# Layered trunk of gated feed-forward blocks, recurrent mixer and final norm

A Trainium2 kernel in Tile, and a series of changes to it. Each change is traced through the code, then its result is given.

The kernel keeps the activations feature-major in `xT` and splits the fp32 operands of its large weight products into a high and a low F32R part, so that each of these products is three matmuls accumulated in PSUM. In `ffn`, the first 256 hidden columns use plain projections; each later block of 512 runs through `gated`, a seven-product Winograd scheme whose left operands come from `xh`, `xl` and the sums built by `combine`. Weights arrive by DMA into the `half` and `raw` tiles, ScalarE and VectorE split them into `whi` and `wlo`, TensorE multiplies, and `contraction` adds the down projection back into `xT`. The blocks are Python generators advanced step by step, so one block's loads overlap the previous block's contraction. Tracked dependencies and the limited slots of each tag order the work outside the `manual_schedule` block; priorities choose only among ready work.

## The inputs

The reference program's inputs, by name, type and shape:

~~~text
x: float32 [1, 512, 1024]
ffn1_norm: float32 [2, 1024]
ffn1_w_gate: float32 [2, 1024, 2816]
ffn1_w_up: float32 [2, 1024, 2816]
ffn1_w_down: float32 [2, 2816, 1024]
mix_norm: float32 [2, 1024]
w_in: float32 [2, 1024, 6168]
w_out: float32 [2, 2048, 1024]
mlstm_conv_w: float32 [2, 4, 1024]
mlstm_conv_b: float32 [2, 1024]
mlstm_gate_b: float32 [2, 8]
mlstm_norm: float32 [2, 512]
ssd_conv_w: float32 [2, 4, 2048]
ssd_conv_b: float32 [2, 2048]
ssd_dt_bias: float32 [2, 16]
ssd_a_log: float32 [2, 16]
ssd_d: float32 [2, 16]
ssd_norm: float32 [2, 1024]
cm_conv_w: float32 [2, 31, 512]
cm_conv_b: float32 [2, 512]
cm_ln_g: float32 [2, 512]
cm_ln_b: float32 [2, 512]
ffn2_norm: float32 [2, 1024]
ffn2_w_gate: float32 [2, 1024, 2816]
ffn2_w_up: float32 [2, 1024, 2816]
ffn2_w_down: float32 [2, 2816, 1024]
final_norm: float32 [1024]
~~~

## The kernel

This version passes the check below. Parts that the changes do not touch are left out, as marked.

~~~python
from itertools import chain
from contextlib import ExitStack, contextmanager
import concourse.bass as bass
import concourse.tile as tile
from concourse import mybir
from concourse._compat import with_exitstack
from concourse.masks import make_identity
F32 = mybir.dt.float32
F32R = mybir.dt.float32r
AF = mybir.ActivationFunctionType
ALU = mybir.AluOpType
PSUM = bass.MemoryType.PSUM
DRAM = bass.MemoryType.DRAM
P = 128
S = 512
D = 1024
KT = D // P
NCH = S // P
MH = 4
SH = 16
SG = 4
CK = 31
RMS_EPS = 1e-6
LN_EPS = 1e-5
NEG = -1e30
C_Q, C_K, C_V, C_O, C_I = 0, 512, 1024, 1536, 2048
C_Z, C_XS, C_B, C_C, C_DT, C_GA, C_GB = 2056, 3080, 4104, 4616, 5128, 5144, 5656
LATE = 3000
EARLY = 100
AFTER = 40
SOON = 200
@with_exitstack
def trunk(ctx: ExitStack, tc: tile.TileContext, I: dict, out: bass.AP):
# ... lines 34 to 37 left out
    const = ctx.enter_context(tc.tile_pool(name="const", bufs=1))
    wp = ctx.enter_context(tc.tile_pool(name="wp", bufs=1))
    ap_ = ctx.enter_context(tc.tile_pool(name="ap", bufs=1))
    tp = ctx.enter_context(tc.tile_pool(name="tp", bufs=1))
    class Phase:
        @contextmanager
        def __call__(self, name):
            with tc.tile_pool(name=name, bufs=1) as self.pool:
                yield
        def tile(self, *args, **kwargs):
            return self.pool.tile(*args, **kwargs)
    mp_ = Phase()
    dr = ctx.enter_context(tc.tile_pool(name="dr", bufs=1, space=DRAM))
    ps_p = ctx.enter_context(tc.tile_pool(name="ps_p", bufs=4, space=PSUM))
    ps_m = ctx.enter_context(tc.tile_pool(name="ps_m", bufs=4, space=PSUM))
    def pacc():
        return ps_p.tile([P, S], F32, tag="acc", name="pacc")
    def pmix():
        return ps_m.tile([P, S], F32, tag="mix", name="pmix")
    def tmp():
        return tp.tile([P, S], F32, tag="t", name="tmp", bufs=6)
    def atile():
        return ap_.tile([P, S], F32R, tag="a", name="atile", bufs=12)
    def mtile():
        return mp_.tile([P, S], F32, tag="m", name="mtile", bufs=9)
    ident = const.tile([P, P], F32, name="ident")
    make_identity(nc, ident)
    ones = const.tile([P, P], F32, name="ones")
    nc.vector.memset(ones, 1.0)
    tri = const.tile([P, P], F32, name="tri")
    nc.gpsimd.affine_select(tri, ones, pattern=[[1, P]], base=0, channel_multiplier=-1,
                            compare_op=ALU.is_ge, fill=0.0)
    xT = [const.tile([P, S], F32, name=f"xT{k}") for k in range(KT)]
    xh = [const.tile([P, S], F32R, name=f"xh{k}") for k in range(KT)]
    xl = [const.tile([P, S], F32R, name=f"xl{k}") for k in range(KT)]
    upads = [const.tile([P, S + CK - 1], F32, name=f"upad{i}") for i in range(2)]
    for t in upads:
        nc.gpsimd.memset(t[:, 0:CK - 1], 0.0)
    eps_r = const.tile([P, 1], F32, name="eps_r")
    nc.vector.memset(eps_r, RMS_EPS)
    eps_l = const.tile([P, 1], F32, name="eps_l")
    nc.vector.memset(eps_l, LN_EPS)
    @contextmanager
    def shifted(n):
        before = tc.cur_priority
        tc.cur_priority = before + n
        yield
        tc.cur_priority = before
    def columns(name, items, bufs=1, eng=nc.gpsimd):
        st = tp.tile([P, P], F32, tag="pst", name="pst", bufs=1)
        n = 0
        off = []
        for src in items:
            v = src.rearrange("(n p) -> n p", p=P)
            off.append(n)
            eng.dma_start(st[n:n + v.shape[0], :], v)
            n += v.shape[0]
        yield
        col = const.tile([P, n], F32, tag=name, name=name, bufs=bufs)
# ... lines 97 to 100 left out
    def flat(a):
        return a.rearrange("w c -> (w c)")
    early = [0]
    def stream(src, nk, n):
        with shifted(-early[0]):
            raw = wp.tile([P, 2048], F32, tag="raw", name="raw", bufs=3)
            v = raw[:, :nk * n].rearrange("p (k n) -> p k n", n=n)
            k0 = c0 = 0
            for s in src if isinstance(src, list) else [src]:
                k, w = s.shape[1:]
                nc.sync.dma_start(v[:, k0:k0 + k, c0:c0 + w], s)
                k0, c0 = (k0, c0 + w) if k == nk else (k0 + k, c0)
        return v
    def half():
        return mp_.tile([P, 1024], F32, tag="half", name="half", bufs=6)
    def halves(src):
        out = []
        for j in range(2):
            with shifted(-early[0]):
                v = half().rearrange("p (k n) -> p k n", n=512)
                nc.sync.dma_start(v, src[:, 2 * j:2 * j + 2, :])
                out.append(v)
        return out
    def split_w(v):
        with shifted(-early[0]):
            nk, n = v.shape[1], v.shape[2]
            hi = wp.tile([P, 1024], F32R, tag="whi", name="whi", bufs=3)
            lo = wp.tile([P, 1024], F32R, tag="wlo", name="wlo", bufs=3)
            hv = hi[:, :nk * n].rearrange("p (k n) -> p k n", n=n)
            lv = lo[:, :nk * n].rearrange("p (k n) -> p k n", n=n)
            nc.scalar.copy(hv, v)
            nc.vector.tensor_tensor(lv, v, hv.bitcast(F32), op=sub)
        return hv, lv
    def split_a(src):
        h, lo = atile(), atile()
        nc.scalar.copy(h, src)
        nc.vector.tensor_tensor(lo, src, h.bitcast(F32), op=sub)
        return h, lo
    def mm3(ps, terms, start=True, stop=True):
        n = len(terms)
        for k, (wh, wl, ah, al) in enumerate(terms):
            nc.tensor.matmul(ps, wh, ah, start=start and k == 0, stop=False)
            nc.tensor.matmul(ps, wh, al, start=False, stop=False)
            nc.tensor.matmul(ps, wl, ah, start=False, stop=stop and k == n - 1)
    def proj(v, m):
        hv, lv = split_w(v[:, :, m * P:(m + 1) * P])
        ps = pacc()
        mm3(ps, [(hv[:, k, :], lv[:, k, :], xh[k], xl[k]) for k in range(KT)])
        return ps
    def rstd_cols(ps, n, eps, r=None):
        if r is None:
            r = tp.tile([P, NCH], F32, tag="rc", name="rc", bufs=4)
        nc.scalar.activation(r, ps, AF.Sqrt, bias=eps, scale=1.0 / n)
        nc.vector.reciprocal(r, r)
        return r
    def rows(r):
        ps = pmix()
        for c in range(NCH):
            nc.tensor.transpose(ps[:, c * P:(c + 1) * P], r[:, c:c + 1].to_broadcast([P, P]), ident)
        return ps
    def stat(s, n, eps, r=None):
        ps = pmix()
        for c in range(NCH):
            nc.tensor.matmul(ps[:, c:c + 1], s[:, c * P:(c + 1) * P], ones[:, 0:1], start=True, stop=True)
        return rstd_cols(ps[:, 0:NCH], n, eps, r)
    class Norm:
        def __init__(self, gcol):
            self.g = gcol
            self.sums = None
            self.ss = tp.tile([P, S], F32, tag="ss", name="ss", bufs=1)
        def prep(self, k):
            self.split(k)
            self.square(k)
        def split(self, k, src=None):
            src = xT[k] if src is None else src
            nc.scalar.activation(xh[k], src, AF.Copy, scale=self.g[:, k:k + 1])
            nc.vector.scalar_tensor_tensor(xl[k], src, self.g[:, k:k + 1], xh[k].bitcast(F32), op0=mul, op1=sub)
        def square(self, k):
            if k == 0:
                nc.scalar.activation(self.ss, xT[k], AF.Square)
            else:
                sq = tmp()
                nc.scalar.activation(sq, xT[k], AF.Square)
                nc.vector.tensor_tensor(self.ss, self.ss, sq, op=add)
        def finish(self):
            self.R = tp.tile([P, S], F32, tag="R", name="R", bufs=1)
            with shifted(AFTER):
                self.r = tp.tile([P, NCH], F32, tag="nr", name="nr", bufs=2)
                stat(self.ss, D, eps_r, self.r) if self.sums is None else rstd_cols(self.sums, D, eps_r, self.r)
                nc.scalar.copy(self.R, rows(self.r))
            return self
        def combine(self):
            self.comb = []
            for k in range(KT // 2):
                lo = mp_.tile([P, 1024], F32R, tag="c", name="clo", bufs=8)
                hi = mp_.tile([P, 1024], F32R, tag="c", name="chi", bufs=8)
                g1, g2 = tmp(), tmp()
                nc.vector.tensor_scalar(g1, xT[k], self.g[:, k:k + 1], None, op0=mul)
                nc.vector.tensor_scalar(g2, xT[k + 4], self.g[:, k + 4:k + 5], None, op0=mul)
                a, b, c, d = g1[:, 0:256], g1[:, 256:512], g2[:, 0:256], g2[:, 256:512]
                t = half()
                a5, a6, a7, a3 = [t[:, i * 256:(i + 1) * 256] for i in range(4)]
                nc.vector.tensor_tensor(a5, d, b, op=sub)
                nc.vector.scalar_tensor_tensor(a6, a5, -1.0, a, op0=mul, op1=sub)
                nc.vector.tensor_tensor(a7, a, b, op=sub)
                nc.vector.scalar_tensor_tensor(a3, a6, -1.0, c, op0=mul, op1=sub)
                nc.scalar.copy(hi, t)
                nc.vector.tensor_tensor(lo, t, hi.bitcast(F32), op=sub)
                self.comb.append((hi, lo))
        def left(self, name, k, t):
            if name in ("11", "12", "22"):
                c = (name[0] == "2") * 256 + t * P
                k += (name[1] == "2") * 4
                return xh[k][:, c:c + P], xl[k][:, c:c + P]
            c = ("5", "6", "7", "3").index(name) * 256 + t * P
            return [v[:, c:c + P] for v in self.comb[k]]
        def apply(self):
            for k in range(KT):
                t = atile().bitcast(F32)
                nc.vector.scalar_tensor_tensor(t, xT[k], self.g[:, k:k + 1], self.R, op0=mul, op1=mul)
                nc.scalar.copy(xh[k], t)
                nc.vector.tensor_tensor(xl[k], t, xh[k].bitcast(F32), op=sub)
    def contract(acts, wrows, scale, nxt):
        for _ in contraction(acts, wrows, scale, nxt):
            pass
    def contraction(acts, wrows, scale, nxt):
        nk = len(acts)
        per = 2048 // nk // (2 * P) * 2 * P
        step = 1024 // nk // P * P
        for o in range(0, D, per):
            v = stream([w[:, o:o + per].rearrange("(k p) d -> p k d", p=P) for w in wrows], nk, per)
            for q in range(0, per, step):
                hv, lv = split_w(v[:, :, q:q + step])
                tiles = [[(hv[:, k, m * P:(m + 1) * P], lv[:, k, m * P:(m + 1) * P], *acts[k]) for k in range(nk)]
                         for m in range(step // P)]
                pss = []
                if o + q == 0:
                    pss = [pacc() for _ in tiles[0:2]]
                    for part in (slice(0, max(nk - 2, 1)), slice(max(nk - 2, 1), nk)):
                        for ps, terms in zip(pss, tiles):
                            mm3(ps, terms[part], part.start == 0, part.stop == nk)
                for m, terms in enumerate(tiles):
                    d = (o + q) // P + m
                    if m < len(pss):
                        ps = pss[m]
                    else:
                        ps = pacc()
                        mm3(ps, terms)
                    with shifted(-SOON):
                        if scale == 1.0:
                            nc.vector.tensor_tensor(xT[d], ps, xT[d], op=add)
                        else:
                            nc.vector.scalar_tensor_tensor(xT[d], ps, scale, xT[d], op0=mul, op1=add)
                    if nxt is not None:
                        nxt.prep(d)
                    if d % 2:
                        yield
    def gated(nrm, wg, wu, c0, acts):
        g1 = halves(wg[:, 0:4, c0:c0 + 512])
        def product(left, right, ps, start=True):
            for _ in product_halves(left, right, ps, start):
                pass
        def product_halves(left, right, ps, start=True):
            more = dict(skip_group_check=not start)
            split = [split_w(v) for v in right]
            order = ((0, 0), (0, 1), (1, 0), (1, 1)) if left != "22" else ((0, 0), (1, 0), (0, 1), (1, 1))
            for n, (j, t) in enumerate(order):
                    if n == 2:
                        yield
                    hv, lv = split[j]
                    for i in range(2):
                        k = 2 * j + i
                        ah, al = nrm.left(left, k, t)
                        nc.tensor.matmul(ps[t], ah, hv[:, i, :], start=start and k == 0, stop=False, **more)
                        nc.tensor.matmul(ps[t], ah, lv[:, i, :], start=False, stop=False, **more)
                        nc.tensor.matmul(ps[t], al, hv[:, i, :], start=False, stop=k == 3, **more)
        def plus(a, b):
            with shifted(-early[0]):
                for j, v in enumerate(a):
                    nc.gpsimd.dma_start(v, b[:, 2 * j:2 * j + 2, :], accum_op=add)
        r = nrm.r
        two = range(2)
        A = [pacc() for _ in two]
        first = product_halves("11", g1, A)
        yield next(first)
        dg2, du1, du2 = wg[:, 4:8, c0:c0 + 512], wu[:, 0:4, c0:c0 + 512], wu[:, 4:8, c0:c0 + 512]
        g2 = stream(dg2, 4, 512)
        g2 = [g2[:, 0:2, :], g2[:, 2:4, :]]
        for _ in first:
            pass
        plus(g1, du1)
        u1 = halves(du1)
        plus(u1, du2)
        u2 = halves(du2)
        u = [mp_.tile([P, S], F32, tag="u", name="u", bufs=3) for _ in two]
        with shifted(-SOON):
            for t in two:
                nc.scalar.copy(u[t], A[t])
        yield
        product("12", g2, A, start=False)
        gate = [tmp() for _ in two]
        with shifted(-SOON):
            for t in two:
                nc.scalar.activation(gate[t], A[t], AF.Silu, scale=r[:, t:t + 1])
        C = [pacc() for _ in two]
        product("5", g1, C)
        plus(g1, du2)
        B = [pmix() for _ in two]
        product("6", g1, B)
        plus(g1, dg2)
        w = [tmp() for _ in two]
        with shifted(-SOON):
            for t in two:
                nc.vector.tensor_tensor(u[t], B[t], u[t], op=add)
                nc.vector.tensor_tensor(w[t], C[t], u[t], op=add)
        E = [pacc() for _ in two]
        product("7", u1, E)
        with shifted(-SOON):
            for t in two:
                nc.vector.tensor_tensor(w[t], E[t], w[t], op=add)
        product("3", u2, C, start=False)
        act = [tmp() for _ in two] + w
        with shifted(-SOON):
            for t in two:
                nc.vector.tensor_tensor(act[t], C[t], u[t], op=add)
                nc.vector.scalar_tensor_tensor(act[t], act[t], r[:, t:t + 1], gate[t], op0=mul, op1=mul)
        product("22", g1, E, start=False)
        with shifted(-SOON):
            for t in two:
                nc.vector.tensor_tensor(u[t], E[t], u[t], op=add)
                nc.scalar.activation(u[t], u[t], AF.Silu, scale=r[:, 2 + t:3 + t])
                nc.vector.scalar_tensor_tensor(w[t], w[t], r[:, 2 + t:3 + t], u[t], op0=mul, op1=mul)
        yield
        for m in range(4):
            ps = pmix()
            for c in range(NCH):
                nc.tensor.transpose(ps[:, c * P:(c + 1) * P], act[c][:, m * P:(m + 1) * P], ident)
            with shifted(-SOON):
                acts.append(split_a(ps))
        yield
    def ffn(nrm, wg, wu, wd, nxt, side=iter(()), pair=None, ready=(), final=None):
        ready = list(ready)
        wg = wg.rearrange("(k p) f -> p k f", p=P)
        wu = wu.rearrange("(k p) f -> p k f", p=P)
        blocks = [([], f) for f in range(256, dff, 512)]
        blocks = [(gated(nrm, wg, wu, f, acts), acts, f) for acts, f in blocks]
        for gi in range(len(blocks) + 1):
            last = gi == len(blocks)
            if gi == 0:
                acts, f0 = [], 0
                vg, vu = pair or [stream(w[:, :, 0:256], KT, 256) for w in (wg, wu)]
                ahead = not ready
                if ahead:
                    nrm.combine()
                for m in range(2):
                    pg, pu = ready.pop(0) if ready else (proj(vg, m), proj(vu, m))
                    a, b = tmp(), tmp()
                    with shifted(-SOON):
                        nc.vector.tensor_tensor(a, pg, nrm.R, op=mul)
                        nc.scalar.activation(a, a, AF.Silu)
                        nc.vector.tensor_tensor(b, pu, nrm.R, op=mul)
                        nc.vector.tensor_tensor(a, a, b, op=mul)
                        acts.append(split_a(a))
                early[0] = EARLY
            else:
                steps, acts, f0 = blocks[gi - 1]
                next(steps)
            if last:
                for _ in held:
                    pass
            else:
                next(blocks[gi][0])
            if gi:
                if last and final:
                    final.gather()
                next(steps)
            if gi == 0 and not ahead:
                nrm.combine()
            if not last:
                next(blocks[gi][0])
            next(side, None)
            after = nxt() if nxt and last else None
            sign = 0.5 if gi == 0 else -0.5
            if last and final:
                final.finish(acts, wd[f0:f0 + len(acts) * P, :], sign)
            else:
                held = contraction(acts, [wd[f0:f0 + len(acts) * P, :]], sign, after)
                if gi == len(blocks) - 1 and not final:
                    next(held)
                    next(held)
                else:
                    for _ in held:
                        pass
        return after
    def squares(tiles):
        s = tmp()
        nc.scalar.activation(s, tiles[0], AF.Square)
        for t in tiles[1:]:
            q = tmp()
            nc.scalar.activation(q, t, AF.Square)
            nc.vector.tensor_tensor(s, s, q, op=add)
        return s
    def mixer(l, nrm, par, nxt):
        R = nrm.R
        W = I["w_in"][l].rearrange("(k p) c -> p k c", p=P)
        WO = I["w_out"][l]
        def cols(c0, n):
            return W[:, :, c0:c0 + n]
        graw = tmp()[:, 0:KT * 24].rearrange("p (k n) -> p k n", n=24)
        nc.gpsimd.dma_start(graw[:, :, 0:8], cols(C_I, 8))
        nc.gpsimd.dma_start(graw[:, :, 8:24], cols(C_DT, 16))
        brow = mp_.tile([P, 56], F32, tag="brow", name="brow")
        dec = mp_.tile([P, 8], F32, tag="dec", name="dec")
        nc.gpsimd.dma_start(brow[:, 0:8], I["mlstm_gate_b"][l:l + 1, :].partition_broadcast(P))
        nc.gpsimd.dma_start(brow[:, 8:24], I["ssd_dt_bias"][l:l + 1, :].partition_broadcast(P))
        nc.gpsimd.dma_start(brow[:, 24:40], I["ssd_a_log"][l:l + 1, :].partition_broadcast(P))
        nc.gpsimd.dma_start(brow[:, 40:56], I["ssd_d"][l:l + 1, :].partition_broadcast(P))
        drow = brow[:, 40:56].rearrange("p (o h) -> p o h", o=1).broadcast_to([P, NCH, SH])
        sm = lambda n, nm: mp_.tile([P, n], F32, tag=nm, name=nm)
        dt = sm(64, "dt").rearrange("p (c h) -> p c h", h=SH)
        nlc = sm(64, "nlc").rearrange("p (c h) -> p c h", h=SH)
        dte = sm(64, "dte").rearrange("p (c h) -> p c h", h=SH)
        et = sm(64, "et").rearrange("p (c h) -> p c h", h=SH)
        ecs = sm(64, "ecs").rearrange("p (c h) -> p c h", h=SH)
        ssd_rows = dr.tile([SH, S], F32, tag="ssd_rows", name="ssd_rows", bufs=1)
        av = sm(16, "av").rearrange("p (c h) -> p c h", h=MH)
        en = sm(16, "en").rearrange("p (c h) -> p c h", h=MH)
        ws = sm(12, "ws").rearrange("p (c h) -> p c h", h=MH)
        mc = sm(16, "mc")[0:MH, :]
        ml_rows = dr.tile([MH, 7 * P], F32, tag="ml_rows", name="ml_rows", bufs=1)
        ml_dec = dr.tile([1, MH * 2], F32, tag="ml_dec", name="ml_dec", bufs=1)
        cs = lambda c: slice(c * P, (c + 1) * P)
        end = lambda t, c: t[:, (c + 1) * P - 1:(c + 1) * P]
        def gates():
            gw = mp_.tile([P, KT, 48], F32R, tag="gw", name="gw")
            nc.scalar.copy(gw[:, :, 0:24], graw)
            nc.vector.tensor_tensor(gw[:, :, 24:48], graw, gw[:, :, 0:24].bitcast(F32), op=sub)
            pg = pmix()
            for k in range(KT):
                nc.tensor.matmul(pg[0:48, :], gw[:, k, :], xh[k], start=k == 0, stop=False)
                nc.tensor.matmul(pg[0:48, :], gw[:, k, :], xl[k], start=False, stop=k == KT - 1)
            gs = tmp()
            nc.vector.tensor_tensor(gs[0:48, :], pg[0:48, :], R[0:48, :], op=mul)
            yield
            pt = pmix()
            for c in range(NCH):
                nc.tensor.transpose(pt[:, c * 48:(c + 1) * 48], gs[0:48, c * P:(c + 1) * P], ident[0:48, 0:48])
            scratch = tmp()
            part = lambda o, n: scratch[:, o:o + n]
            gt = part(0, 96).rearrange("p (c h) -> p c h", h=24)
            ptv = pt[:, 0:192].rearrange("p (c h) -> p c h", h=48)
            nc.vector.tensor_tensor(gt, ptv[:, :, 0:24],
                                    brow[:, 0:24].rearrange("p (o h) -> p o h", o=1).broadcast_to([P, NCH, 24]),
                                    op=add)
            nc.vector.tensor_tensor(gt, gt, ptv[:, :, 24:48], op=add)
            e = part(96, 80).rearrange("p (c h) -> p c h", h=20)
            s1 = part(176, 80).rearrange("p (c h) -> p c h", h=20)
            s2 = part(256, 80).rearrange("p (c h) -> p c h", h=20)
            lp = part(336, 80).rearrange("p (c h) -> p c h", h=20)
            arow = part(496, 16)
            with tc.issue_after(nc.scalar.activation(e, gt[:, :, 4:24], AF.Abs).ins):
                nc.scalar.activation(arow, brow[:, 24:40], AF.Exp)
            nc.scalar.activation(e, e, AF.Exp, scale=-1.0)
            nc.vector.tensor_scalar(s1, e, 2.0, None, op0=add)
            nc.vector.reciprocal(s1, s1)
            nc.vector.tensor_tensor(s1, s1, e, op=mul)
# ... lines 467 to 470 left out
            nc.vector.scalar_tensor_tensor(lp, lp, 2.0, s1, op0=add, op1=mul)
            cin = part(416, 80).rearrange("p (c h) -> p c h", h=20)
            nc.vector.scalar_tensor_tensor(cin[:, :, 0:4], gt[:, :, 4:8], 0.0, lp[:, :, 0:4], op0=mn, op1=sub)
            nc.vector.scalar_tensor_tensor(dt, gt[:, :, 8:24], 0.0, lp[:, :, 4:20], op0=mx, op1=add)
            nc.vector.scalar_tensor_tensor(cin[:, :, 4:20], dt, -1.0,
                                           arow.rearrange("p (o h) -> p o h", o=1).broadcast_to([P, NCH, SH]),
                                           op0=mul, op1=mul)
            yield
# ... lines 479 to 481 left out
            nc.tensor.matmul(pc[:, 80:160], ones, cflat, start=True, stop=True)
            lt = sm(160, "lt")
            nc.vector.tensor_copy(lt, pc[:, 0:160])
            lc = lt[:, 0:80].rearrange("p (c h) -> p c h", h=20)
            tot = lt[:, 80:160].rearrange("p (c h) -> p c h", h=20)
            lcs, tots = lc[:, :, 4:20], tot[:, :, 4:20]
            rt = sm(64, "rt").rearrange("p (h c) -> p h c", c=NCH)
            nc.vector.tensor_copy(rt, lcs.rearrange("p c h -> p h c"))
            nc.scalar.activation(ecs, lcs, AF.Exp)
# ... lines 491 to 502 left out
            yield
            ar, lr, Mx, Ar = [atile().bitcast(F32)[0:MH, :] for _ in range(4)]
            pa, pl = pmix(), pmix()
            for c in range(NCH):
                nc.tensor.transpose(pa[0:MH, c * P:(c + 1) * P], av[:, c, :], ident)
                nc.tensor.transpose(pl[0:MH, c * P:(c + 1) * P], lc[:, c, 0:4], ident)
            nc.vector.tensor_copy(ar, pa[0:MH, :])
            nc.vector.tensor_copy(lr, pl[0:MH, :])
            for c in range(NCH):
                init = NEG if c == 0 else mc[:, c - 1:c]
                nc.vector.tensor_tensor_scan(Mx[:, cs(c)], ar[:, cs(c)], ar[:, cs(c)], init, op0=mx, op1=mx)
                nc.vector.tensor_tensor(mc[:, c:c + 1], end(Mx, c), end(lr, c), op=add)
            for c in range(1, NCH):
                nc.scalar.activation(Ar[:, cs(c)], Mx[:, cs(c)], AF.Exp, scale=-1.0, bias=mc[:, c - 1:c])
            for c in range(3):
                nc.vector.tensor_tensor(mc[:, 8 + c:9 + c], end(lr, c), mc[:, c:c + 1], op=sub)
            for c in range(1, 3):
                nc.scalar.activation(mc[:, 3 + c:4 + c], mc[:, 8 + c:9 + c], AF.Exp, bias=mc[:, c - 1:c])
            nc.vector.tensor_tensor(lr, lr, Mx, op=add)
            nc.scalar.activation(lr, lr, AF.Exp, scale=-1.0)
            nc.vector.tensor_scalar(Mx, Mx, -1.0, None, op0=mul)
            for c in range(3):
                nc.scalar.activation(ar[:, cs(c)], ar[:, cs(c)], AF.Exp, bias=mc[:, 8 + c:9 + c])
            yield
            pe = pmix()
            for c in range(3):
                nc.tensor.transpose(pe[:, c * MH:(c + 1) * MH], ar[:, cs(c)], ident[0:MH, 0:MH])
            for c in range(NCH):
                nc.tensor.transpose(pe[:, 12 + c * MH:16 + c * MH], lr[:, cs(c)], ident[0:MH, 0:MH])
            nc.vector.tensor_copy(en, pe[:, 12:28].rearrange("p (c h) -> p c h", h=MH))
            nc.vector.tensor_copy(ws, pe[:, 0:12].rearrange("p (c h) -> p c h", h=MH))
            nc.scalar.dma_start(ml_rows[:, 0:S], Mx)
            nc.scalar.dma_start(ml_rows[:, S:7 * P], Ar[:, P:S])
            nc.scalar.dma_start(ml_dec.rearrange("o (h c) -> (o h) c", c=2), mc[:, 4:6])
            nc.scalar.dma_start(dec, ml_dec.partition_broadcast(P))
            yield
        def conv4(ps, w, b):
            o = mtile()
            nc.scalar.activation(o, ps, AF.Identity, scale=w[3], bias=b)
            for d in range(1, 4):
                nc.vector.scalar_tensor_tensor(o[:, d:], ps[:, 0:S - d], w[3 - d], o[:, d:], op0=mul, op1=add)
            nc.scalar.activation(o, o, AF.Silu)
            return o
# ... lines 546 to 548 left out
        def col(t, i):
            return t[:, i:i + 1]
        def ssd_conv(ps, i):
            return conv4(ps, [col(cB, oB[0] + j * 16 + i) for j in range(4)], col(cC, oC[0] + i))
        def ml_conv(ps, i):
            return conv4(ps, [col(cB, oB[1] + j * 8 + i) for j in range(4)], col(cC, oC[1] + i))
# ... lines 555 to 572 left out
        def conv31(q):
            with shifted(LATE):
              for m in range(2):
                c = 2 * q + m
                o = mp_.tile([P, S], F32, tag="cacc", name="cacc", bufs=4)
# ... lines 578 to 604 left out
        def weights(src, bias):
            rb = mp_.tile([P, S], F32, tag="rb", name="rb", bufs=4)
            nc.gpsimd.dma_start(rb, src.partition_broadcast(P))
            nc.gpsimd.affine_select(rb, rb, pattern=[[0, NCH], [1, P]], base=0, channel_multiplier=-1,
                                    compare_op=ALU.is_ge, fill=NEG)
            for c in range(NCH):
                nc.scalar.activation(rb[:, cs(c)], rb[:, cs(c)], AF.Exp, bias=bias[c])
            return rb
        def scores(kt, qt):
            ps = pmix()
            for c in range(NCH):
                nc.tensor.matmul(ps[:, cs(c)], kt[:, cs(c)], qt[:, cs(c)], start=True, stop=True)
            return ps
        def small():
            return mp_.tile([P, 3 * P + 3], F32, tag="s15", name="small", bufs=4)
        def wide():
            return mp_.tile([P, 768], F32, tag="s3", name="wide", bufs=3)
        def feature_major(srcs, gain):
            ps = pmix()
            for c, src in enumerate(srcs):
                nc.tensor.transpose(ps[:, cs(c)], src, ident)
            h, lo = atile(), atile()
            nc.scalar.activation(h, ps, AF.Copy, scale=gain)
            nc.vector.scalar_tensor_tensor(lo, ps, gain, h.bitcast(F32), op0=mul, op1=sub)
            return h, lo
        def token_major(src, scale):
            ps = pmix()
            for c in range(3):
                nc.tensor.transpose(ps[:, cs(c)], src[:, cs(c)], ident)
            o = small()
            nc.scalar.mul(o[:, 0:3 * P], ps[:, 0:3 * P], scale)
            return o
# ... lines 637 to 647 left out
        def z_proj(q):
            zs = []
            def z_done(c, ps):
                t = mtile()
                nc.scalar.activation(t, ps, AF.Silu)
                zs.append(t)
            Z.append(zs)
            return tok_proj(C_Z + q * 512, z_done)
        Z = []
        def per_head(t, c0, n, h0, nh=4):
            return t[:, c0:c0 + n, h0:h0 + nh].rearrange("p c (h o) -> p c h o", o=1).broadcast_to([P, n, nh, 64])
        def by_head(t):
            return t.rearrange("p c (h e) -> p c h e", e=64)
        def ssd_inner(g, o, z, res):
# ... lines 662 to 667 left out
            sc = mp_.tile([P, S], F32, tag="sc", name="sc", bufs=1)
# ... lines 669 to 671 left out
            xdt, xd = [mp_.tile([P, 2 * MH * (P + 1)], F32, tag="xv", name="xb", bufs=2)[:, 0:1024]
# ... lines 673 to 701 left out
            ssq = tp.tile([P, NCH], F32, tag="rc", name="ssq", bufs=4)
# ... lines 703 to 732 left out
        vt, vw, og = [], [], []
        def tok_proj(c0, done):
            pv = [pacc() for _ in range(NCH)]
            for q in range(2):
# ... lines 737 to 750 left out
        def v_done(c, ps):
            if c % 2 == 0:
                v_done.tile = mp_.tile([P, 2 * MH * (P + 1)], F32, tag="xv", name="v2", bufs=2)
# ... lines 754 to 762 left out
        def o_done(c, ps):
            t = mtile()
            nc.scalar.activation(t, ps, AF.Sigmoid)
            og.append(t)
        def head_proj(q, o):
            vq = stream(cols(C_Q + q * 256, 256), KT, 256)
            vk = stream(cols(C_K + q * 256, 256), KT, 256)
            for m in range(2):
                h = 2 * q + m
                qt = ml_conv(proj(vq, m), h)
                yield
                kt = ml_conv(proj(vk, m), 4 + h)
                o.append((qt, kt))
                yield
        def head_inner(h, qt, kt, res):
# ... lines 778 to 798 left out
            ssq = tp.tile([P, NCH], F32, tag="rc", name="ssq", bufs=4)
            sq = tmp()
            for j in range(2):
# ... lines 802 to 807 left out
                den = tp.tile([P, 2], F32, tag="den", name="den", bufs=4)
# ... lines 809 to 824 left out
        def weave(inner, fill, rate, rest=True):
            for _ in inner:
                for _ in range(rate):
                    next(fill, None)
            if not rest:
                return
            for _ in fill:
                pass
        def both(a, b):
            live = [a, b]
            while live:
                live = [g for g in live if next(g, live) is not live]
                yield
        def drain(*gens):
            for g in gens:
                for _ in g:
                    pass
        def spread(gen, steps):
            for s in steps:
                yield next(gen) if s else None
        def alternate(a, b):
            live = [a, b]
            while live:
                for g in list(live):
                    if next(g, live) is live:
                        live.remove(g)
                    else:
                        yield
        def heads(q, o, res):
            return both(head_inner(2 * q, *o[0], res), head_inner(2 * q + 1, *o[1], res))
        G = [{} for _ in range(4)]
        HP = [[], []]
# ... lines 857 to 874 left out
    class Final:
        def gather(self):
            o = [mp_.tile([P, 1024], F32, tag="c", name="fo", bufs=8) for _ in range(NCH + 1)]
            *o, self.g = [[t[:, q * S:(q + 1) * S] for q in range(2)] for t in o]
            self.o = [list(t) for t in zip(*o)]
            for q, g in enumerate(self.g):
                row = I["final_norm"][q * S:(q + 1) * S].rearrange("(o d) -> o d", o=1)
                nc.gpsimd.dma_start(g, row.partition_broadcast(P))
            for q in range(2):
                for c in range(NCH):
                    ps = pmix()
                    for m in range(4):
                        nc.tensor.transpose(ps[:, m * P:(m + 1) * P], xT[4 * q + m][:, c * P:(c + 1) * P], ident)
                    if c % 2:
                        nc.scalar.copy(self.o[q][c], ps)
                    else:
                        nc.vector.tensor_copy(self.o[q][c], ps)
        def finish(self, acts, wrows, scale):
            nk = len(acts)
            ss = tp.tile([P, 4 * NCH], F32, tag="fss", name="fss")
            ov = out.rearrange("b (c p) d -> p (b c) d", p=P)
            def mms(ps, c, k0, sp):
                hv, lv = sp
                for k in range(k0, k0 + 2):
                    ah, al = [t[:, c * P:(c + 1) * P] for t in acts[k]]
                    nc.tensor.matmul(ps, ah, hv[:, k - k0, :], start=k == 0, stop=False)
                    nc.tensor.matmul(ps, ah, lv[:, k - k0, :], start=False, stop=False)
                    nc.tensor.matmul(ps, al, hv[:, k - k0, :], start=False, stop=k == nk - 1)
            def done(ps, c, q):
                o = self.o[q][c]
                nc.vector.scalar_tensor_tensor(o, ps, scale, o, op0=mul, op1=add)
                nc.scalar.activation(tmp(), o, AF.Square, accum_out=ss[:, q * NCH + c:q * NCH + c + 1])
                self.o[q][c] = t = tmp() if q else o
                nc.vector.tensor_tensor(t, o, self.g[q], op=mul)
            def w(q):
                v = stream(wrows[:, q * S:(q + 1) * S].rearrange("(k p) d -> p k d", p=P), nk, S)
                for k in range(0, nk, 2):
                    yield k, split_w(v[:, k:k + 2, :])
            acc = [pacc(), pacc(), pacc(), pmix()]
            for k, sp in w(0):
                for c in range(NCH):
                    mms(acc[c], c, k, sp)
            sps = list(w(1))
            for c in range(NCH):
                done(acc[c], c, 0)
            for c in range(NCH):
                ps = pacc()
                for k, sp in sps:
                    mms(ps, c, k, sp)
                done(ps, c, 1)
                r = tp.tile([P, 2], F32, tag="den", name="fr", bufs=4)[:, 0:1]
                nc.vector.tensor_tensor(r, ss[:, c:c + 1], ss[:, NCH + c:NCH + c + 1], op=add)
                nc.scalar.activation(r, r, AF.Sqrt, bias=eps_r, scale=1.0 / D)
                nc.vector.reciprocal(r, r)
                nc.scalar.mul(self.o[0][c], self.o[0][c], r)
                nc.vector.tensor_scalar(self.o[1][c], self.o[1][c], r, None, op0=mul)
                for q in range(2):
                    [nc.scalar, nc.sync][q].dma_start(ov[:, c, q * S:(q + 1) * S], self.o[q][c])
    first = columns("g1", [I["ffn1_norm"][0]], eng=nc.scalar)
    next(first)
    x = I["x"].rearrange("b (c p) d -> p (b c) d", p=P)
    scope = ExitStack()
    scope.enter_context(mp_("ff0"))
    vs = [half(), half()]
    v = wp.tile([P, 2048], F32, tag="raw", name="raw", bufs=3)
    vs = [t.rearrange("p (k n) -> p k n", n=256) for t in vs + [v[:, 0:1024], v[:, 1024:2048]]]
    pair = [wp.tile([P, 2048], F32, tag="raw", name="raw", bufs=3).rearrange("p (k n) -> p k n", n=256)
            for _ in range(2)]
    def load_x(q):
        nc.sync.dma_start(vs[q], x[:, :, q * 256:(q + 1) * 256])
    def load_w(i, m):
        w = I[("ffn1_w_gate", "ffn1_w_up")[i]][0].rearrange("(k p) f -> p k f", p=P)
        nc.sync.dma_start(pair[i][:, :, m * P:(m + 1) * P], w[:, :, m * P:(m + 1) * P])
# ... lines 948 to 951 left out
    load_x(3)
    load_w(1, 0)
    load_w(0, 1)
    load_w(1, 1)
    with tc.manual_schedule(engines={mybir.EngineType.PE, mybir.EngineType.DVE, mybir.EngineType.Activation}):
        px, sp = {}, []
        ssq = tp.tile([P, NCH, 8], F32, tag="ssq0", name="ssq0")[:, :, 0:4]
        def take(q):
            for k in (2 * q, 2 * q + 1):
                px[k] = ps = pacc() if k in (4, 5, 6) else pmix()
                for c in range(NCH):
                    nc.tensor.transpose(ps[:, c * P:(c + 1) * P], vs[q][:, c, k % 2 * P:(k % 2 + 1) * P], ident)
        def keep(*ks):
            for k in ks:
                nc.vector.tensor_copy(xT[k], px[k])
        def squares0(q, *cs):
            for c in cs:
                nc.scalar.activation(tmp()[:, 0:256], vs[q][:, c, :], AF.Square, accum_out=ssq[:, c, q:q + 1])
        def products(i, ks):
            hv, lv = sp[i]
            for k in ks:
                nc.tensor.matmul(ready[i], hv[:, k, :], xh[k], start=k == 0, stop=False)
                nc.tensor.matmul(ready[i], hv[:, k, :], xl[k], start=False, stop=False)
                nc.tensor.matmul(ready[i], lv[:, k, :], xh[k], start=False, stop=k == KT - 1)
        def split_x(q):
            for k in (2 * q, 2 * q + 1):
                nrm.split(k, px[k])
        def weights0(m, i):
            sp.append(split_w(pair[i][:, :, m * P:(m + 1) * P]))
        try:
            next(first)
        except StopIteration as e:
            nrm = Norm(e.value[0])
        take(0)
        split_x(0)
# ... lines 987 to 1010 left out
        nrm.sums = tp.tile([P, NCH], F32, tag="rc", name="sums", bufs=4)
# ... lines 1012 to 1017 left out
    def load_params(l):
        par = {}
        pars.append(par)
        par["A"], _ = yield from columns("pA", [flat(I["cm_conv_w"][l])])
        par["B"] = yield from columns("pB", [flat(I["ssd_conv_w"][l]), flat(I["mlstm_conv_w"][l]), I["ffn1_norm"][l],
                                             I["mix_norm"][l], I["ffn2_norm"][l], I["mlstm_norm"][l],
                                             I["cm_conv_b"][l]], 2)
        par["C"] = yield from columns("pC", [I["ssd_conv_b"][l], I["mlstm_conv_b"][l], I["ssd_norm"][l],
                                             I["cm_ln_g"][l], I["cm_ln_b"][l]])
    def gain(l, i):
        t, off = pars[l]["B"]
        return t[:, off[i]:off[i] + KT]
# ... lines 1030 to 1047 left out
_INS = ['x', 'ffn1_norm', 'ffn1_w_gate', 'ffn1_w_up', 'ffn1_w_down', 'mix_norm', 'w_in', 'w_out',
# ... lines 1049 to 1051 left out
_OUTS = [((1, 512, 1024), 'float32')]
def kernel(**inputs):
# ... lines 1054 to 1060 left out
    for name in _INS:
        a = _np.ascontiguousarray(inputs[name])
        arrays[f"in_{name}_dram"] = a
        args[name] = nc.dram_tensor(f"in_{name}_dram", a.shape, _mybir.dt.from_np(a.dtype), kind="ExternalInput").ap()
    shape, dtype = _OUTS[0]
    out = nc.dram_tensor("out_0_dram", shape, _mybir.dt.from_np(_np.dtype(dtype)), kind="ExternalOutput").ap()
# ... lines 1067 to 1071 left out
~~~

## The check

Each version is built for the chip and then run in the instruction-level simulator with its race detector on. The run must end, and the outputs must be finite and agree with the reference within bounds. A version can fail by a data race (a PSUM bank conflict among them), a semaphore race, a deadlock, NaN or inf, wrong values, a read of memory that it has not written, or a refusal by the build. The simulator fills memory that was never written with NaN and refuses most reads of bytes that still belong to an earlier tile. Tile gives a tile its slot at its first write; tiles of one tag take their slots in the order in which the code first writes them, while other ready work may be reordered; a deadlock over slots is found when the kernel is built.

## Change 1, to the kernel above

~~~diff
--- before.py
+++ after.py
@@ -276,43 +276,41 @@
                         nc.tensor.matmul(ps[t], al, hv[:, i, :], start=False, stop=k == 3, **more)
         def plus(a, b):
             with shifted(-early[0]):
-                for j, v in enumerate(a):
-                    nc.gpsimd.dma_start(v, b[:, 2 * j:2 * j + 2, :], accum_op=add)
+                for v, w in zip(a, b):
+                    nc.vector.tensor_tensor(v, v, w, op=add)
         r = nrm.r
         two = range(2)
         A = [pacc() for _ in two]
         first = product_halves("11", g1, A)
         yield next(first)
-        dg2, du1, du2 = wg[:, 4:8, c0:c0 + 512], wu[:, 0:4, c0:c0 + 512], wu[:, 4:8, c0:c0 + 512]
-        g2 = stream(dg2, 4, 512)
+        u1 = halves(wu[:, 0:4, c0:c0 + 512])
+        g2 = stream(wg[:, 4:8, c0:c0 + 512], 4, 512)
         g2 = [g2[:, 0:2, :], g2[:, 2:4, :]]
+        u2 = halves(wu[:, 4:8, c0:c0 + 512])
         for _ in first:
             pass
-        plus(g1, du1)
-        u1 = halves(du1)
-        plus(u1, du2)
-        u2 = halves(du2)
         u = [mp_.tile([P, S], F32, tag="u", name="u", bufs=3) for _ in two]
         with shifted(-SOON):
             for t in two:
                 nc.scalar.copy(u[t], A[t])
         yield
+        plus(g1, u1)
+        C = [pacc() for _ in two]
+        product("5", g1, C)
         product("12", g2, A, start=False)
         gate = [tmp() for _ in two]
         with shifted(-SOON):
             for t in two:
                 nc.scalar.activation(gate[t], A[t], AF.Silu, scale=r[:, t:t + 1])
-        C = [pacc() for _ in two]
-        product("5", g1, C)
-        plus(g1, du2)
+        plus(g1, u2)
         B = [pmix() for _ in two]
         product("6", g1, B)
-        plus(g1, dg2)
         w = [tmp() for _ in two]
         with shifted(-SOON):
             for t in two:
                 nc.vector.tensor_tensor(u[t], B[t], u[t], op=add)
                 nc.vector.tensor_tensor(w[t], C[t], u[t], op=add)
+        plus(u1, u2)
         E = [pacc() for _ in two]
         product("7", u1, E)
         with shifted(-SOON):
@@ -324,6 +322,7 @@
             for t in two:
                 nc.vector.tensor_tensor(act[t], C[t], u[t], op=add)
                 nc.vector.scalar_tensor_tensor(act[t], act[t], r[:, t:t + 1], gate[t], op0=mul, op1=mul)
+        plus(g1, g2)
         product("22", g1, E, start=False)
         with shifted(-SOON):
             for t in two:
~~~

The change replaces the accumulating DMAs in `plus` with `nc.vector.tensor_tensor` adds over tiles already loaded, moves the `u1` and `u2` loads forward, and issues product "5" before product "12". Two things are to be checked: whether `g1`, `u1`, `u2` and `g2` hold the intended sums at each product, and whether the `half`, `raw` and `acc` slots cover the tiles now live together.

`plus` adds tile `w` into tile `v` in place, and `split_w` reads the sum before the matmuls. `g1` enters product "11" unchanged; `plus(g1, u1)` precedes "5", `plus(g1, u2)` precedes "6" and `plus(g1, g2)` precedes "22". `u1` gains `u2` only after `g1` has taken the plain `u1`, just before "7". `u2` reaches "3" and `g2` reaches "12" untouched. The tracked reads and writes of these tiles keep that order, so each product gets the sum it had before.

`g1`, `u1` and `u2` take 2 + 2 + 2 of six `half` slots; each `combine` tile is finished by its own `lo` subtraction. `g2` holds one of three `raw` slots, which leaves two to the `contraction` streams, and each of those is freed by its own splits. `A` holds two of four `acc` slots while `pss` takes two; later `A` and `C` fill all four, and the `gate` activations free `A` ahead of `E`.

By the Trainium skill's "PSUM — Partial Sum Buffer", a start clears written-bits only in its own 2 KiB bank. `A` and `C` tiles are one bank each, so "12" still adds onto "11" after "5" has started.

Verdict: it passes the check.

Result: the version passed the check.

## Change 2, on top of change 1

~~~diff
--- before.py
+++ after.py
@@ -67,16 +67,16 @@
     tri = const.tile([P, P], F32, name="tri")
     nc.gpsimd.affine_select(tri, ones, pattern=[[1, P]], base=0, channel_multiplier=-1,
                             compare_op=ALU.is_ge, fill=0.0)
+    eps_r = const.tile([P, 1], F32, name="eps_r")
+    nc.vector.memset(eps_r, RMS_EPS)
+    eps_l = const.tile([P, 1], F32, name="eps_l")
+    nc.vector.memset(eps_l, LN_EPS)
     xT = [const.tile([P, S], F32, name=f"xT{k}") for k in range(KT)]
     xh = [const.tile([P, S], F32R, name=f"xh{k}") for k in range(KT)]
     xl = [const.tile([P, S], F32R, name=f"xl{k}") for k in range(KT)]
     upads = [const.tile([P, S + CK - 1], F32, name=f"upad{i}") for i in range(2)]
     for t in upads:
         nc.gpsimd.memset(t[:, 0:CK - 1], 0.0)
-    eps_r = const.tile([P, 1], F32, name="eps_r")
-    nc.vector.memset(eps_r, RMS_EPS)
-    eps_l = const.tile([P, 1], F32, name="eps_l")
-    nc.vector.memset(eps_l, LN_EPS)
     @contextmanager
     def shifted(n):
         before = tc.cur_priority
@@ -246,11 +246,10 @@
                     else:
                         ps = pacc()
                         mm3(ps, terms)
-                    with shifted(-SOON):
-                        if scale == 1.0:
-                            nc.vector.tensor_tensor(xT[d], ps, xT[d], op=add)
-                        else:
-                            nc.vector.scalar_tensor_tensor(xT[d], ps, scale, xT[d], op0=mul, op1=add)
+                    if scale == 1.0:
+                        nc.vector.tensor_tensor(xT[d], ps, xT[d], op=add)
+                    else:
+                        nc.vector.scalar_tensor_tensor(xT[d], ps, scale, xT[d], op0=mul, op1=add)
                     if nxt is not None:
                         nxt.prep(d)
                     if d % 2:
@@ -354,12 +353,11 @@
                 for m in range(2):
                     pg, pu = ready.pop(0) if ready else (proj(vg, m), proj(vu, m))
                     a, b = tmp(), tmp()
-                    with shifted(-SOON):
-                        nc.vector.tensor_tensor(a, pg, nrm.R, op=mul)
-                        nc.scalar.activation(a, a, AF.Silu)
-                        nc.vector.tensor_tensor(b, pu, nrm.R, op=mul)
-                        nc.vector.tensor_tensor(a, a, b, op=mul)
-                        acts.append(split_a(a))
+                    nc.vector.tensor_tensor(a, pg, nrm.R, op=mul)
+                    nc.scalar.activation(a, a, AF.Silu)
+                    nc.vector.tensor_tensor(b, pu, nrm.R, op=mul)
+                    nc.vector.tensor_tensor(a, a, b, op=mul)
+                    acts.append(split_a(a))
                 early[0] = EARLY
             else:
                 steps, acts, f0 = blocks[gi - 1]
@@ -373,10 +371,10 @@
                 if last and final:
                     final.gather()
                 next(steps)
+            if not last:
+                next(blocks[gi][0])
             if gi == 0 and not ahead:
                 nrm.combine()
-            if not last:
-                next(blocks[gi][0])
             next(side, None)
             after = nxt() if nxt and last else None
             sign = 0.5 if gi == 0 else -0.5
@@ -409,7 +407,6 @@
         nc.gpsimd.dma_start(graw[:, :, 0:8], cols(C_I, 8))
         nc.gpsimd.dma_start(graw[:, :, 8:24], cols(C_DT, 16))
         brow = mp_.tile([P, 56], F32, tag="brow", name="brow")
-        dec = mp_.tile([P, 8], F32, tag="dec", name="dec")
         nc.gpsimd.dma_start(brow[:, 0:8], I["mlstm_gate_b"][l:l + 1, :].partition_broadcast(P))
         nc.gpsimd.dma_start(brow[:, 8:24], I["ssd_dt_bias"][l:l + 1, :].partition_broadcast(P))
         nc.gpsimd.dma_start(brow[:, 24:40], I["ssd_a_log"][l:l + 1, :].partition_broadcast(P))
@@ -425,7 +422,7 @@
         av = sm(16, "av").rearrange("p (c h) -> p c h", h=MH)
         en = sm(16, "en").rearrange("p (c h) -> p c h", h=MH)
         ws = sm(12, "ws").rearrange("p (c h) -> p c h", h=MH)
-        mc = sm(16, "mc")[0:MH, :]
+        dec = sm(8, "dec")
         ml_rows = dr.tile([MH, 7 * P], F32, tag="ml_rows", name="ml_rows", bufs=1)
         ml_dec = dr.tile([1, MH * 2], F32, tag="ml_dec", name="ml_dec", bufs=1)
         cs = lambda c: slice(c * P, (c + 1) * P)
@@ -456,7 +453,7 @@
             s1 = part(176, 80).rearrange("p (c h) -> p c h", h=20)
             s2 = part(256, 80).rearrange("p (c h) -> p c h", h=20)
             lp = part(336, 80).rearrange("p (c h) -> p c h", h=20)
-            arow = part(496, 16)
+            arow = sm(16, "arow")
             with tc.issue_after(nc.scalar.activation(e, gt[:, :, 4:24], AF.Abs).ins):
                 nc.scalar.activation(arow, brow[:, 24:40], AF.Exp)
             nc.scalar.activation(e, e, AF.Exp, scale=-1.0)
@@ -507,6 +504,7 @@
                 nc.tensor.transpose(pl[0:MH, c * P:(c + 1) * P], lc[:, c, 0:4], ident)
             nc.vector.tensor_copy(ar, pa[0:MH, :])
             nc.vector.tensor_copy(lr, pl[0:MH, :])
+            mc = sm(16, "mc")[0:MH, :]
             for c in range(NCH):
                 init = NEG if c == 0 else mc[:, c - 1:c]
                 nc.vector.tensor_tensor_scan(Mx[:, cs(c)], ar[:, cs(c)], ar[:, cs(c)], init, op0=mx, op1=mx)
@@ -890,7 +888,7 @@
                         nc.vector.tensor_copy(self.o[q][c], ps)
         def finish(self, acts, wrows, scale):
             nk = len(acts)
-            ss = tp.tile([P, 4 * NCH], F32, tag="fss", name="fss")
+            ss = tp.tile([P, 2 * NCH], F32, tag="fss", name="fss")
             ov = out.rearrange("b (c p) d -> p (b c) d", p=P)
             def mms(ps, c, k0, sp):
                 hv, lv = sp
@@ -954,7 +952,7 @@
     load_w(1, 1)
     with tc.manual_schedule(engines={mybir.EngineType.PE, mybir.EngineType.DVE, mybir.EngineType.Activation}):
         px, sp = {}, []
-        ssq = tp.tile([P, NCH, 8], F32, tag="ssq0", name="ssq0")[:, :, 0:4]
+        ssq = tp.tile([P, NCH, 4], F32, tag="ssq0", name="ssq0")
         def take(q):
             for k in (2 * q, 2 * q + 1):
                 px[k] = ps = pacc() if k in (4, 5, 6) else pmix()
~~~

The change moves the second step of the first `gated` block ahead of `nrm.combine()`, drops two priority shifts, and rearranges or resizes several small tiles. Two things are to be checked: whether every column read from `mc`, `arow`, `ss` and `ssq` is written in the new tiles, and whether `combine` can get its `half` slots while `g1`, `u1` and `u2` are live.

In `gates`, `mc` columns 0 to 3 are written in the scan loop, 8 to 10 by the subtractions, and 4 and 5 by the `AF.Exp` calls, each ahead of its reads. `arow` has one `AF.Exp` write before the `cin` read. `done` fills columns 0 to 7 of the 8 in `ss`, and `ssq` keeps its [P, 4, 4] shape. This place holds.

`half` has `bufs=6`. When `ffn` is given `ready`, `ahead` is False: the first step writes `g1` (2), and the second, now ahead of `combine`, writes `u1` and `u2` (4). First writes of a tag keep code order, so `t`, first written by `nc.vector.tensor_tensor(a5, d, b, op=sub)`, needs a seventh slot.

A slot frees only after `split_w` has read `u1` for "7", `u2` for "3" or `g1` for "22". Those splits queue for `whi` (`bufs=3`). Product "5" holds two; "12" takes its left operands from `xh` and `xl` and passes through the third; "6" then takes it and waits for another. The matmuls of "5" and "6" read `nrm.comb`, which waits for `t`. The circle is closed: a deadlock.

Verdict: it deadlocks.

Result: the version deadlocked.

~~~text
DeadlockException: Deadlock detected!
Tile pst_889 (needed by I-890, InstDMACopy from kernel.py::93) is waiting for a slot of tag 'pst' (without tag= or offset=, a tile's tag is its name) of pool 'tp' (bufs=1); all of that tag's slots are held by pst_491.
Tile half_445 (needed by I-446, InstTensorTensor from kernel.py::203) is waiting for a slot of tag 'half' (without tag= or offset=, a tile's tag is its name) of pool 'ff0' (bufs=6); all of that tag's slots are held by half_387, half_389, half_413, half_415, half_419, half_421.
Tile raw_963 (needed by I-964, InstDMACopy from kernel.py::111) is waiting for a slot of tag 'raw' (without tag= or offset=, a tile's tag is its name) of pool 'wp' (bufs=3); all of that tag's slots are held by raw_417, raw_863, raw_897.
[cut]
~~~

## Change 3, on top of change 1

~~~diff
--- before.py
+++ after.py
@@ -67,16 +67,16 @@
     tri = const.tile([P, P], F32, name="tri")
     nc.gpsimd.affine_select(tri, ones, pattern=[[1, P]], base=0, channel_multiplier=-1,
                             compare_op=ALU.is_ge, fill=0.0)
+    eps_r = const.tile([P, 1], F32, name="eps_r")
+    nc.vector.memset(eps_r, RMS_EPS)
+    eps_l = const.tile([P, 1], F32, name="eps_l")
+    nc.vector.memset(eps_l, LN_EPS)
     xT = [const.tile([P, S], F32, name=f"xT{k}") for k in range(KT)]
     xh = [const.tile([P, S], F32R, name=f"xh{k}") for k in range(KT)]
     xl = [const.tile([P, S], F32R, name=f"xl{k}") for k in range(KT)]
     upads = [const.tile([P, S + CK - 1], F32, name=f"upad{i}") for i in range(2)]
     for t in upads:
         nc.gpsimd.memset(t[:, 0:CK - 1], 0.0)
-    eps_r = const.tile([P, 1], F32, name="eps_r")
-    nc.vector.memset(eps_r, RMS_EPS)
-    eps_l = const.tile([P, 1], F32, name="eps_l")
-    nc.vector.memset(eps_l, LN_EPS)
     @contextmanager
     def shifted(n):
         before = tc.cur_priority
@@ -246,17 +246,20 @@
                     else:
                         ps = pacc()
                         mm3(ps, terms)
-                    with shifted(-SOON):
-                        if scale == 1.0:
-                            nc.vector.tensor_tensor(xT[d], ps, xT[d], op=add)
-                        else:
-                            nc.vector.scalar_tensor_tensor(xT[d], ps, scale, xT[d], op0=mul, op1=add)
+                    if scale == 1.0:
+                        nc.vector.tensor_tensor(xT[d], ps, xT[d], op=add)
+                    else:
+                        nc.vector.scalar_tensor_tensor(xT[d], ps, scale, xT[d], op0=mul, op1=add)
                     if nxt is not None:
                         nxt.prep(d)
                     if d % 2:
                         yield
     def gated(nrm, wg, wu, c0, acts):
         g1 = halves(wg[:, 0:4, c0:c0 + 512])
+        u1 = halves(wu[:, 0:4, c0:c0 + 512])
+        g2 = stream(wg[:, 4:8, c0:c0 + 512], 4, 512)
+        g2 = [g2[:, 0:2, :], g2[:, 2:4, :]]
+        u2 = halves(wu[:, 4:8, c0:c0 + 512])
         def product(left, right, ps, start=True):
             for _ in product_halves(left, right, ps, start):
                 pass
@@ -281,14 +284,7 @@
         r = nrm.r
         two = range(2)
         A = [pacc() for _ in two]
-        first = product_halves("11", g1, A)
-        yield next(first)
-        u1 = halves(wu[:, 0:4, c0:c0 + 512])
-        g2 = stream(wg[:, 4:8, c0:c0 + 512], 4, 512)
-        g2 = [g2[:, 0:2, :], g2[:, 2:4, :]]
-        u2 = halves(wu[:, 4:8, c0:c0 + 512])
-        for _ in first:
-            pass
+        yield from product_halves("11", g1, A)
         u = [mp_.tile([P, S], F32, tag="u", name="u", bufs=3) for _ in two]
         with shifted(-SOON):
             for t in two:
@@ -354,12 +350,11 @@
                 for m in range(2):
                     pg, pu = ready.pop(0) if ready else (proj(vg, m), proj(vu, m))
                     a, b = tmp(), tmp()
-                    with shifted(-SOON):
-                        nc.vector.tensor_tensor(a, pg, nrm.R, op=mul)
-                        nc.scalar.activation(a, a, AF.Silu)
-                        nc.vector.tensor_tensor(b, pu, nrm.R, op=mul)
-                        nc.vector.tensor_tensor(a, a, b, op=mul)
-                        acts.append(split_a(a))
+                    nc.vector.tensor_tensor(a, pg, nrm.R, op=mul)
+                    nc.scalar.activation(a, a, AF.Silu)
+                    nc.vector.tensor_tensor(b, pu, nrm.R, op=mul)
+                    nc.vector.tensor_tensor(a, a, b, op=mul)
+                    acts.append(split_a(a))
                 early[0] = EARLY
             else:
                 steps, acts, f0 = blocks[gi - 1]
@@ -409,7 +404,6 @@
         nc.gpsimd.dma_start(graw[:, :, 0:8], cols(C_I, 8))
         nc.gpsimd.dma_start(graw[:, :, 8:24], cols(C_DT, 16))
         brow = mp_.tile([P, 56], F32, tag="brow", name="brow")
-        dec = mp_.tile([P, 8], F32, tag="dec", name="dec")
         nc.gpsimd.dma_start(brow[:, 0:8], I["mlstm_gate_b"][l:l + 1, :].partition_broadcast(P))
         nc.gpsimd.dma_start(brow[:, 8:24], I["ssd_dt_bias"][l:l + 1, :].partition_broadcast(P))
         nc.gpsimd.dma_start(brow[:, 24:40], I["ssd_a_log"][l:l + 1, :].partition_broadcast(P))
@@ -425,7 +419,7 @@
         av = sm(16, "av").rearrange("p (c h) -> p c h", h=MH)
         en = sm(16, "en").rearrange("p (c h) -> p c h", h=MH)
         ws = sm(12, "ws").rearrange("p (c h) -> p c h", h=MH)
-        mc = sm(16, "mc")[0:MH, :]
+        dec = sm(8, "dec")
         ml_rows = dr.tile([MH, 7 * P], F32, tag="ml_rows", name="ml_rows", bufs=1)
         ml_dec = dr.tile([1, MH * 2], F32, tag="ml_dec", name="ml_dec", bufs=1)
         cs = lambda c: slice(c * P, (c + 1) * P)
@@ -456,7 +450,7 @@
             s1 = part(176, 80).rearrange("p (c h) -> p c h", h=20)
             s2 = part(256, 80).rearrange("p (c h) -> p c h", h=20)
             lp = part(336, 80).rearrange("p (c h) -> p c h", h=20)
-            arow = part(496, 16)
+            arow = sm(16, "arow")
             with tc.issue_after(nc.scalar.activation(e, gt[:, :, 4:24], AF.Abs).ins):
                 nc.scalar.activation(arow, brow[:, 24:40], AF.Exp)
             nc.scalar.activation(e, e, AF.Exp, scale=-1.0)
@@ -507,6 +501,7 @@
                 nc.tensor.transpose(pl[0:MH, c * P:(c + 1) * P], lc[:, c, 0:4], ident)
             nc.vector.tensor_copy(ar, pa[0:MH, :])
             nc.vector.tensor_copy(lr, pl[0:MH, :])
+            mc = sm(16, "mc")[0:MH, :]
             for c in range(NCH):
                 init = NEG if c == 0 else mc[:, c - 1:c]
                 nc.vector.tensor_tensor_scan(Mx[:, cs(c)], ar[:, cs(c)], ar[:, cs(c)], init, op0=mx, op1=mx)
@@ -890,7 +885,7 @@
                         nc.vector.tensor_copy(self.o[q][c], ps)
         def finish(self, acts, wrows, scale):
             nk = len(acts)
-            ss = tp.tile([P, 4 * NCH], F32, tag="fss", name="fss")
+            ss = tp.tile([P, 2 * NCH], F32, tag="fss", name="fss")
             ov = out.rearrange("b (c p) d -> p (b c) d", p=P)
             def mms(ps, c, k0, sp):
                 hv, lv = sp
@@ -954,7 +949,7 @@
     load_w(1, 1)
     with tc.manual_schedule(engines={mybir.EngineType.PE, mybir.EngineType.DVE, mybir.EngineType.Activation}):
         px, sp = {}, []
-        ssq = tp.tile([P, NCH, 8], F32, tag="ssq0", name="ssq0")[:, :, 0:4]
+        ssq = tp.tile([P, NCH, 4], F32, tag="ssq0", name="ssq0")
         def take(q):
             for k in (2 * q, 2 * q + 1):
                 px[k] = ps = pacc() if k in (4, 5, 6) else pmix()
~~~

The change loads `u1`, `g2` and `u2` beside `g1` at the start of `gated`, drops two priority shifts, and rearranges or resizes several small tiles. Two things are to be checked: whether `combine`, when called after the first `gated` step, can get `half` slots without waiting on products that need `comb`, and whether `mc`, created later inside `gates`, is written before each read.

`gated` now writes `g1`, `u1` and `u2` before its first yield, which is two tiles each, and `half` has `bufs=6`. `yield from product_halves("11", g1, A)` yields once, so the step count is unchanged. When `ffn` is given `ready`, `ahead` is False and `nrm.combine()` follows that first step. First writes of a tag keep code order, so all six slots are taken when `nc.vector.tensor_tensor(a5, d, b, op=sub)` wants one for `t`.

The last readers of these six are the `split_w` calls of "7" for `u1`, "3" for `u2` and "22" for `g1`. They queue for `whi`, which has three slots. "5" holds two; "12" reads `xh` and `xl`, so it passes through the third; "6" takes that slot and its second tile waits. The matmuls of "5" and "6" need `nrm.comb`, `comb` needs `t`, and `t` needs a `half` slot. Nothing in the circle can move.

`mc` is sound: columns 0 to 3 are written in the scan loop, 8 to 10 by the subtractions and 4 and 5 by `AF.Exp`, all before their reads. The build still stops on the deadlock.

Verdict: it deadlocks.

Result: the version deadlocked.

~~~text
DeadlockException: Deadlock detected!
Tile pst_889 (needed by I-890, InstDMACopy from kernel.py::93) is waiting for a slot of tag 'pst' (without tag= or offset=, a tile's tag is its name) of pool 'tp' (bufs=1); all of that tag's slots are held by pst_491.
Tile half_429 (needed by I-430, InstTensorTensor from kernel.py::203) is waiting for a slot of tag 'half' (without tag= or offset=, a tile's tag is its name) of pool 'ff0' (bufs=6); all of that tag's slots are held by half_387, half_389, half_391, half_393, half_397, half_399.
Tile raw_963 (needed by I-964, InstDMACopy from kernel.py::111) is waiting for a slot of tag 'raw' (without tag= or offset=, a tile's tag is its name) of pool 'wp' (bufs=3); all of that tag's slots are held by raw_395, raw_805, raw_897.
[cut]
~~~
